# A change to a kernel

A Trainium2 kernel in raw Bass. Each change is traced through the code before it is run; then its result is given, and at the end why.

## The inputs

From the reference program:

~~~python
D_MODEL = 1024
BATCH = 1
SEQ = 256
DEPTH = 2
DEC_BATCH = 1
DEC_SEQ = 32
PAST_LEN = 256
CHUNK = 64
D_RNN = D_MODEL
RNN_BLOCKS = 16
RNN_BW = D_RNN // RNN_BLOCKS
CONV_W = 4
RG_C = 8.0
HEAD_DIM = 64
N_Q_HEADS = D_MODEL // HEAD_DIM
N_KV_HEADS = 2
GQA = N_Q_HEADS // N_KV_HEADS
WINDOW = 128
WIN_CHUNKS = WINDOW // CHUNK
ROPE_THETA = 10000.0
N_EXPERTS = 64
TOP_K = 8
N_GROUPS = 8
TOPK_GROUPS = 4
D_EXPERT = 256
D_SHARED = 256
ROUTED_SCALE = 2.5
MOE_BLOCK = 128
DN_ALPHA = (2 * DEPTH) ** 0.25
DN_BETA = (8 * DEPTH) ** -0.25
LN_EPS = 1e-5
Q_OFF = D_RNN
K_OFF = Q_OFF + N_Q_HEADS * HEAD_DIM
V_OFF = K_OFF + N_KV_HEADS * HEAD_DIM
GR_OFF = V_OFF + N_KV_HEADS * HEAD_DIM
GA_OFF = GR_OFF + D_MODEL
IN_COLS = GA_OFF + D_MODEL
kernel_name = 'hawk_swa_moe_streaming_step'
~~~

The reference program's inputs, by name, type and shape:

~~~text
x_prompt: float32 [1, 256, 1024]
x_sample: float32 [1, 32, 1024]
cache_k: float32 [2, 1, 128, 2, 64]
cache_v: float32 [2, 1, 128, 2, 64]
state_h: float32 [2, 1, 1024]
state_conv: float32 [2, 1, 3, 1024]
w_in: float32 [2, 1024, 4352]
conv_w: float32 [2, 4, 1024]
conv_b: float32 [2, 1024]
w_a: float32 [2, 16, 64, 64]
b_a: float32 [2, 1024]
w_x: float32 [2, 16, 64, 64]
b_x: float32 [2, 1024]
a_param: float32 [2, 1024]
sinks: float32 [2, 16]
w_br_rnn: float32 [2, 1024, 1024]
w_br_attn: float32 [2, 1024, 1024]
w_out: float32 [2, 1024, 1024]
ln1_g: float32 [2, 1024]
ln1_b: float32 [2, 1024]
w_router: float32 [2, 1024, 64]
e_bias: float32 [2, 64]
w1: float32 [2, 64, 1024, 256]
w3: float32 [2, 64, 1024, 256]
w2: float32 [2, 64, 256, 1024]
ws1: float32 [2, 1024, 256]
ws3: float32 [2, 1024, 256]
ws2: float32 [2, 256, 1024]
ln2_g: float32 [2, 1024]
ln2_b: float32 [2, 1024]
~~~

## The kernel

This version passes the check below. Parts that the changes do not touch are left out, as marked.

~~~python
from contextlib import ExitStack
import concourse.bass as bass
from concourse import mybir
F32 = mybir.dt.float32
F32R = mybir.dt.float32r
I32 = mybir.dt.int32
ALU = mybir.AluOpType
ACT = mybir.ActivationFunctionType
AX_X = mybir.AxisListType.X
P = 128
D = 1024
KC = D // P
TP, TS = 256, 32
T = TP + TS
TOK = [(0, 128), (128, 128), (256, 32)]
NT = len(TOK)
HD = 64
NQ = D // HD
NKV = 2
CONV_W = 4
RG_C = 8.0
NE, TOPK, NG, TOPG = 64, 8, 8, 4
EPG = NE // NG
DE = 256
ME = DE // P
ROUTED_SCALE = 2.5
SCALE = HD ** -0.5
WIN = 128
PAST = 256
CHUNK = 64
LN_EPS = 1e-5
Q_OFF, K_OFF = D, 2 * D
V_OFF = K_OFF + NKV * HD
GR_OFF = V_OFF + NKV * HD
GA_OFF = GR_OFF + D
CAP = 64
SWAP = (0, 1, 5, 6)
QUAD = 4
NQUAD = NE // QUAD
MAX_ROUNDS = -(-T // CAP)
XC = (CONV_W - 1) + TP + (CONV_W - 1) + TS
US = TP + (CONV_W - 1)
U = US + TS
V_CW, V_CB, V_BA, V_BX, V_AP, V_G1, V_B1, V_G2, V_B2, V_H0, V_CS = 0, 4, 5, 6, 7, 8, 9, 10, 11, 12, 13
NV = 16
CONSTS = dict(ident=P, upper=P, ones=P, mask=3 * P, cos=T, sin=T, iota=QUAD * CAP, pads=4, thr=MAX_ROUNDS - 1, valid=NT, blank=NT)
# ... lines 47 to 50 left out
NCONST = _n
BIG = 1.0e30
MARK = -3.0e38
Z_RNN, Z_Q, Z_K, Z_V, Z_LRU, Z_GATE, Z_OUT, Z_FILL1, Z_SH2, Z_FILL2, Z_N = 0, 8, 16, 17, 18, 34, 50, 58, 66, 74, 82
Z_HALF = Z_N // 2
Z_FIRST = KC // 2
PIECES = ([("in", 256 * j) for j in range(4)] + [("q", j) for j in range(4)] + [("in", K_OFF)]
# ... lines 58 to 60 left out
ND = len(PIECES)
D_IN, D_Q, D_KV, D_G, D_BR, D_OUT, D_ROUTER = 0, 4, 8, 9, 17, 25, 29
RING = 3
DMAS = {"q": 4, "br_attn": 2}
SLOT_INC = [sum(16 * DMAS.get(PIECES[d][0], 1) for d in range(s, ND, RING)) for s in range(RING)]
VECTOR_DMAS, CACHED_DMAS = 11, 6
EXPERTS_AFTER = (D_G, D_G + 2, D_G + 4, D_BR, D_BR + 2, D_BR + 4)
GATES_AHEAD = ((0, 1), (2, 3), (4,))
GATES_WITH = ((5, 6), (7,), (8,), (9, 10), (11,), (12, 13), (14,), (15,))
H_WITH = 2
FREE = 1
def piece_landed(L, d):
    return L * SLOT_INC[d % RING] + sum(16 * DMAS.get(PIECES[x][0], 1) for x in range(d % RING, d + 1, RING))
def z_count(L, i):
    return Z_FIRST + L * Z_HALF + i // 2
def build(nc, inp, out, depth, alpha):
    with ExitStack() as ctx:
        def sb(name, shape, dt=F32, scope=ctx):
            return scope.enter_context(nc.sbuf_tensor(name, shape, dt))
        def sem(name):
            return ctx.enter_context(nc.semaphore(name))
        ps = ctx.enter_context(nc.psum_tensor("ps", [P, 8, 512], F32))
        cst = sb("cst", [P, NCONST])
        C = {k: cst[:, C_AT[k]:C_AT[k] + w] for k, w in CONSTS.items()}
        ident = C["ident"]
        experts = sb("experts", [P, QUAD, 3, KC * DE])
        dense = sb("dense", [P, RING, KC * 256])
        xT = sb("xT", [P, KC, T])
# ... lines 89 to 112 left out
        S = sb("S", [P, 2, 2, 3 * P], scope=s1)
# ... lines 114 to 131 left out
        xh = sb("xh", [P, NT, D], F32R, scope=s2)
        xl = sb("xl", [P, NT - 1, D], F32R, scope=s2)
        s2a = ExitStack()
        tok = sb("tok", [P, NT, D], scope=s2a)
        s2a.close()
        xg = sb("xg", [P, KC, QUAD * CAP], scope=s2)
        oh = sb("oh", [P, NT, QUAD * CAP], F32R, scope=s2)
        ohT = sb("ohT", [P, 2, T], F32R, scope=s2)
        og = sb("og", [P, NT, QUAD * CAP], scope=s2)
        hid = sb("hid", [P, DE], scope=s2)
        hidT = sb("hidT", [P, ME, 2 * CAP], scope=s2)
        s2b = ExitStack()
        rt = sb("rt", [P, NT, NE], scope=s2b)
# ... lines 145 to 156 left out
        s2b.close()
        yh = sb("yh", [P, 2, D], F32R, scope=s2)
        yl = sb("yl", [P, 2, D], F32R, scope=s2)
        gsl = sb("gsl", [P, 2], scope=s2)
        ffT = sb("ffT", [P, KC, T], scope=s2)
        s2.close()
        raw = B1f[:, 0:2 * depth * P].rearrange("p (k l c) -> p k l c", k=2, l=depth)
        ident_in = sem("ident_in")
        consts_in = sem("consts_in")
        vectors_in = sem("vectors_in")
        cached_in = sem("cached_in")
        x_in = sem("x_in")
        rows_ready = sem("rows_ready")
# ... lines 170 to 175 left out
        z_ready = [sem(f"z_ready{b}") for b in range(2)]
        z_free = [sem(f"z_free{b}") for b in range(2)]
# ... lines 178 to 215 left out
        tok_act = sem("tok_act")
        tok_dve = sem("tok_dve")
        y_rows = sem("y_rows")
        var_ready = sem("var_ready")
        dev_ready = sem("dev_ready")
        norm_set = sem("norm_set")
        xh_ready = sem("xh_ready")
        xl_ready = sem("xl_ready")
        logits = sem("logits")
        score_clear = sem("score_clear")
        score_ready = sem("score_ready")
        sel_ready = sem("sel_ready")
        ranks = sem("ranks")
        rounds_set = sem("rounds_set")
        gate_ready = sem("gate_ready")
# ... lines 231 to 249 left out
        next_round = sem("next_round")
        wait_carried = {e.engine: sem(f"wait_carried{i}") for i, e in enumerate((nc.sync, nc.gpsimd, nc.tensor, nc.scalar, nc.vector))}
        block = ctx.enter_context(nc.Block())
        def wait_piece_used(eng, L, d):
# ... lines 254 to 262 left out
            elif d < D_OUT:
                eng.wait_ge(br_rnn_ready if kind == "br_rnn" else br_ready, L * KC + 2 * ((d - D_BR) // 2) + 2)
                return
            elif d < D_ROUTER:
                i = Z_OUT + 2 * (d - D_OUT) + 1
            elif kind == "router":
                eng.wait_ge(logits, L + 1)
                return
            else:
                eng.wait_ge(sh_ready, L * 2 + (1 if kind == "s1" else 2))
                return
            eng.wait_ge(z_ready[i % 2], z_count(L, i) + 1)
        def carry_wait(eng):
            eng.sem_inc(wait_carried[eng.engine], 1)
        @block.sync
        def _(sp):
            sp.dma_start(cst[:, 0:P], inp["consts"][:, 0:P]).then_inc(ident_in, 16)
            xp = inp["x_prompt"].rearrange("b (t p) d -> p (b t) d", p=P)
            sp.dma_start(tok[:, 0:2, :], xp).then_inc(x_in, 16)
            sp.dma_start(tok[0:TS, 2, :], inp["x_sample"].rearrange("b t d -> (b t) d")).then_inc(x_in, 16)
            sp.dma_start(cst[:, P:NCONST], inp["consts"][:, P:NCONST]).then_inc(consts_in, 16)
            def load_piece(L, d):
# ... lines 285 to 291 left out
                elif L > 0:
                    sp.wait_ge(z_ready[1], Z_FIRST + L * Z_HALF - (Z_N - Z_SH2 - KC) // 2)
                if kind == "q":
                    for c in range(2):
# ... lines 296 to 312 left out
            def load_w13(L, i, es):
                for e in es:
                    at = L * NE + i * QUAD + e
                    for j, w in enumerate(("w1", "w3")):
                        src = inp[w].rearrange("l e (p k) c -> (l e) p (k c)", k=KC)[bass.ds(at, 1)]
                        sp.dma_start(experts[:, e, j, :], src.rearrange("o p x -> p (o x)")).then_inc(w13_in[e], 16)
            def load_w2(L, i, u):
                for e in (2 * u, 2 * u + 1):
                    at = L * NE + i * QUAD + e
                    src = inp["w2"].rearrange("l e (m p) c -> (l e) p m c", p=P)[bass.ds(at, 1)]
                    dst = experts[:, e, 2, :].rearrange("p (m c) -> p m c", m=ME)
                    sp.dma_start(dst, src.rearrange("o p m c -> p (o m) c")).then_inc(w2_in[e], 16)
# ... lines 325 to 349 left out
        def _(pool):
# ... lines 351 to 388 left out
            yp = out["y_prompt"].rearrange("b (t p) d -> p (b t) d", p=P)
            pool.dma_start(yp, tok[:, 0:2, :]).then_inc(y_stored, 16)
            pool.dma_start(out["y_sample"].rearrange("b t d -> (b t) d"), tok[0:TS, 2, :]).then_inc(y_stored, 16)
            pool.wait_ge(y_stored, 32)
        @block.tensor
        def _(pe):
            mm, transpose = nc.tensor.matmul, nc.tensor.transpose
            def bank_of(L, i):
                pe.wait_ge(z_free[i % 2], z_count(L, i))
                return ps[:, i % 2, :]
            def over_features(bank, d, col, rhs, n):
                w = dense[:, d % RING, :].rearrange("p (k c) -> p k c", k=KC)
                for k in range(KC):
                    last = mm(bank[:, 0:n], w[:, k, col:col + P], rhs(k), start=k == 0, stop=k == KC - 1)
                return last
            def piece(L, d):
                pe.wait_ge(dense_in[d % RING], piece_landed(L, d))
            def fill_xT(wait):
                for c in range(KC):
                    wait(c)
                    for t, (at, n) in enumerate(TOK):
                        last = transpose(ps[:, c % 2, at:at + n], tok[0:n, t, c * P:c * P + P], ident[0:n, 0:n])
                    last.then_inc(z_ready[c % 2], 1)
            def to_tokens(src):
                for t, (at, n) in enumerate(TOK):
                    for h in range(2):
                        for c in range(4):
                            last = transpose(ps[0:n, 2 + 2 * t + h, c * P:c * P + P], src[:, 4 * h + c, at:at + n], ident)
                        last.then_inc(tok_ps, 1)
            for s in (w13_done, w2_done, c_full, ohT_full, hid_turned, xg_full):
                pe.sem_inc(s, FREE)
            pe.wait_ge(ident_in, 16)
            pe.wait_ge(x_in, 32)
            fill_xT(lambda c: pe.wait_ge(z_free[c % 2], c // 2) if c >= 2 else None)
            pe.wait_ge(vectors_in, VECTOR_DMAS * 16)
            pe.wait_ge(cached_in, CACHED_DMAS * 16)
            for l in range(depth):
                transpose(ps[:, 2, l * P:l * P + P], raw[:, 0, l, :], ident)
                last = transpose(ps[:, 3, l * P:l * P + P], raw[:, 1, l, :], ident)
            last.then_inc(rows_ready, 1)
            pe.wait_ge(consts_in, 16)
            done = pe.alloc_register("quads_done")
            rounds_reg = pe.alloc_register("rounds")
            pe.reg_mov(done, 0)
            for L in range(depth):
                xk = lambda k: xT[:, k, :]
                for b in range(2):
                    pe.wait_ge(z_free[b], Z_FIRST + L * Z_HALF)
                for m in range(KC):
                    if m % 2 == 0:
                        piece(L, D_IN + m // 2)
                    over_features(bank_of(L, Z_RNN + m), D_IN + m // 2, m % 2 * P, xk, T).then_inc(z_ready[m % 2], 1)
                for c in range(KC):
                    if c % 2 == 0:
                        piece(L, D_Q + c // 2)
                    over_features(bank_of(L, Z_Q + c), D_Q + c // 2, c % 2 * P, xk, T).then_inc(z_ready[c % 2], 1)
                piece(L, D_KV)
                over_features(bank_of(L, Z_K), D_KV, 0, xk, T).then_inc(z_ready[Z_K % 2], 1)
                bank = bank_of(L, Z_V)
                w = dense[:, D_KV % RING, :].rearrange("p (k c) -> p k c", k=KC)
                for t, (at, n) in enumerate(TOK):
                    for k in range(KC):
                        last = mm(bank[0:n, t * P:t * P + P], xT[:, k, at:at + n], w[:, k, P:2 * P], start=k == 0, stop=k == KC - 1)
                last.then_inc(z_ready[Z_V % 2], 1)
                pe.wait_ge(wax_in, (L + 1) * 64)
                for c in range(KC):
# ... lines 455 to 458 left out
                def gate_chunks(ms):
                    for m in ms:
                        if m % 2 == 0:
                            piece(L, D_G + m // 2)
                        over_features(bank_of(L, Z_GATE + m), D_G + m // 2, m % 2 * P, xk, T).then_inc(z_ready[m % 2], 1)
                def pair_scores(c):
                    if c == 0:
                        pe.wait_ge(s_exp, L * (KC + 1) + 1)
                    else:
                        pe.wait_ge(s_masked, L * KC + c)
                    for h in range(2):
                        lo, hi = h * HD, h * HD + HD
                        mm(ps[:, 2 + h, 0:TP], qT[lo:hi, c, P:TP], kT[lo:hi, 0:TP], start=True, stop=True)
                        last = mm(ps[:, 2 + h, TP:TP + P], qT[lo:hi, c, 0:P], kT[lo:hi, 0:P], start=True, stop=True)
                    last.then_inc(s_scores, 1)
# ... lines 474 to 507 left out
                def pair_output(c):
                    n = L * (KC + 1) + c + 1
                    pe.wait_ge(s_pT_kept, n + 1)
                    pe.wait_ge(o_ready, n)
                    for h in range(2):
                        lo, hi = h * HD, h * HD + HD
                        pt = PTa[:, c % 2, h, :]
                        mm(ps[lo:hi, 6, P:2 * P], v[:, 0, lo:hi], pt[:, 0:P], start=True, stop=False)
                        mm(ps[lo:hi, 6, P:2 * P], v[:, 1, lo:hi], pt[:, P:2 * P], start=False, stop=True)
                        last = mm(ps[lo:hi, 6, 0:P], v[:, 0, lo:hi], pt[:, 2 * P:3 * P], start=True, stop=True)
                    last.then_inc(s_o, 1)
# ... lines 519 to 537 left out
                carry_wait(pe)
                transpose(ps[0:8 * KC, 7, 0:P], st[:, :, :].rearrange("p v c -> p (v c)"), ident).then_inc(out_rows, 1)
                pe.wait_ge(h_ready, L + 1)
                for j in range(KC // 2):
                    for i, (src, sig) in enumerate(((hT, br_rnn_ready), (qT, br_ready))):
# ... lines 543 to 545 left out
                        for m in (2 * j, 2 * j + 1):
                            if m >= 2 and i == 0:
                                pe.wait_ge(br_used, L * KC + m - 1)
                            over_features(ps[:, 2 + 2 * i + m % 2, :], D_BR + 2 * j + i, m % 2 * P,
                                          lambda k: src[:, k, :], T).then_inc(sig, 1)
                pe.wait_ge(br_used, (L + 1) * KC)
                for m in range(KC):
                    if m % 2 == 0:
                        piece(L, D_OUT + m // 2)
                    over_features(bank_of(L, Z_OUT + m), D_OUT + m // 2, m % 2 * P, lambda k: mT[:, k, :], T)\
                        .then_inc(z_ready[m % 2], 1)
                for b in range(2):
                    pe.wait_ge(z_free[b], z_count(L, Z_OUT + KC))
                pe.wait_ge(out_kept, 2 * L + 2)
                to_tokens(yP)
                pe.wait_ge(tok_act, (2 * L + 1) * NT)
                pe.wait_ge(tok_dve, 2 * L + 1)
                fill_xT(lambda c: bank_of(L, Z_FILL1 + c))
                piece(L, D_ROUTER)
                for b in range(2):
                    pe.wait_ge(z_free[b], z_count(L, Z_FILL1 + KC))
                w = dense[:, D_ROUTER % RING, 0:KC * NE].rearrange("p (k c) -> p k c", k=KC)
                for t, (at, n) in enumerate(TOK):
                    for k in range(KC):
                        last = mm(ps[0:n, 2, t * NE:t * NE + NE], xT[:, k, at:at + n], w[:, k, :], start=k == 0, stop=k == KC - 1)
                last.then_inc(logits, 1)
                def shared_up(j):
                    piece(L, D_ROUTER + 1 + j)
                    for m in range(ME):
                        last = over_features(ps[:, 4 + 2 * j + m, :], D_ROUTER + 1 + j, m * P, xk, T)
                    last.then_inc(sh_ready, 1)
# ... lines 577 to 587 left out
                def shared_down():
                    d = D_ROUTER + 3
                    piece(L, d)
                    pe.wait_ge(sh_hid, (L + 1) * 2)
                    w = dense[:, d % RING, :].rearrange("p (m c) -> p m c", m=ME)
                    for c in range(KC):
                        bank = bank_of(L, Z_SH2 + c)
                        for m in range(ME):
                            last = mm(bank[:, 0:T], w[:, m, c * P:c * P + P], hs[:, m, :], start=m == 0, stop=m == ME - 1)
                        last.then_inc(z_ready[c % 2], 1)
                    for b in range(2):
                        pe.wait_ge(z_free[b], z_count(L, Z_SH2 + KC))
# ... lines 600 to 616 left out
                def up(n, u):
                    pe.wait_ge(xg_kept, n * 4 + 4)
                    pe.wait_ge(hidT_ready, FREE + n * 2 + u)
                    for e in (2 * u, 2 * u + 1):
                        pe.wait_ge(w13_in[e], (n + 1) * 32)
                    for k in range(KC):
                        for e in (2 * u, 2 * u + 1):
                            last = mm(ps[e % 2 * CAP:(e % 2 + 1) * CAP, 2, :], xg[:, k, e * CAP:e * CAP + CAP],
                                      experts[:, e, 0:2, k * DE:k * DE + DE], start=k == 0, stop=k == KC - 1)
                    last.then_inc(w13_done, 1)
                def turn(n, u):
                    pe.wait_ge(hid_ready, FREE + n * 2 + u + 1)
                    for m in range(ME):
                        last = transpose(ps[:, 2, m * P:m * P + P], hid[:, m * P:m * P + P], ident)
                    last.then_inc(hid_turned, 1)
                def down(n, u):
                    pe.wait_ge(hidT_ready, FREE + n * 2 + u + 1)
                    pe.wait_ge(yl_ready, FREE + (n * 2 + u) * 2)
                    for e in (2 * u, 2 * u + 1):
                        pe.wait_ge(w2_in[e], (n + 1) * 16)
                    for b in range(2):
                        for m in range(ME):
                            for e in (2 * u, 2 * u + 1):
                                last = mm(ps[e % 2 * CAP:(e % 2 + 1) * CAP, 3 + b, :], hidT[:, m, e % 2 * CAP:(e % 2 + 1) * CAP],
                                          experts[:, e, 2, m * D + b * 512:m * D + b * 512 + 512], start=m == 0, stop=m == ME - 1)
                        last.then_inc(w2_done, 1)
                def slots_to_tokens(n, u):
                    pe.wait_ge(og_ready, n + 1)
                    pe.wait_ge(ohT_ready, FREE + n * 2 + u)
                    for t in range(NT):
                        last = transpose(ps[:, 7, t * P:t * P + P], og[:, t, u * P:u * P + P], ident)
                    last.then_inc(ohT_full, 1)
                def combine(n, cs=range(KC)):
                    pe.wait_ge(ohT_ready, FREE + n * 2 + 2)
                    pe.wait_ge(yl_ready, FREE + n * 4 + 4)
                    for c in cs:
                        if c >= len(SWAP):
                            pe.wait_ge(c_added, FREE + n * KC + c - len(SWAP) + 1)
                        o = ps[:, SWAP[c % len(SWAP)], 0:T]
                        for u in range(2):
                            mm(o, yh[:, u, c * P:c * P + P], ohT[:, u, :], start=u == 0, stop=False)
                            last = mm(o, yl[:, u, c * P:c * P + P], ohT[:, u, :], start=False, stop=u == 1)
                        last.then_inc(c_full, 1)
# ... lines 660 to 676 left out
                def round_of(q, meanwhile=None):
                    gather(q, q)
                    up(q, 0)
                    if meanwhile:
                        meanwhile()
                    quad(q, first=True)
                    with pe.Fori(1, NQUAD - 1) as i:
                        quad(q + i)
                    quad(q + (NQUAD - 1), last=True)
                    combine(q + (NQUAD - 1))
                    pe.reg_add(done, done, NQUAD)
# ... lines 688 to 695 left out
                to_tokens(ffT)
                pe.wait_ge(tok_act, (2 * L + 2) * NT)
                pe.wait_ge(tok_dve, 2 * L + 2)
                fill_xT(lambda c: bank_of(L, Z_FILL2 + c))
            for b in range(2):
                pe.wait_ge(z_free[b], Z_FIRST + depth * Z_HALF)
            to_tokens(xT)
        @block.scalar
        def _(act):
            activation = nc.scalar.activation
            act.sem_inc(hidT_ready, FREE)
            def rows_of(w, at, n):
                act.dma_start(raw[at * KC:(at + n) * KC, 0, :, :], w).then_inc(vectors_in, 16)
            rows_of(inp["conv_w"].rearrange("l j (c p) -> (j c) l p", p=P), V_CW, CONV_W)
            for at, name in ((V_CB, "conv_b"), (V_BA, "b_a"), (V_BX, "b_x"), (V_AP, "a_param"), (V_G1, "ln1_g"),
# ... lines 711 to 713 left out
            rows_of(inp["state_conv"].rearrange("l b j (c p) -> (b j c) l p", p=P), V_CS, CONV_W - 1)
            def z_item(L, i):
                act.wait_ge(z_ready[i % 2], z_count(L, i) + 1)
                return ps[:, i % 2, :]
            for c in range(0, KC, 2):
                act.wait_ge(z_ready[0], c // 2 + 1)
                activation(xT[:, c, :], ps[:, 0, 0:T], ACT.Copy).then_inc(z_free[0], 1)
            def norm_rows(L, k):
                def root(t):
                    n = TOK[t][1]
                    act.wait_ge(var_ready, (2 * L + k) * NT + (t + 1))
                    activation(mv[0:n, t, 1:2], mv[0:n, t, 1:2], ACT.Sqrt).then_inc(dev_ready, 1)
                root(0)
                for t, (at, n) in enumerate(TOK):
                    if t < NT - 1:
                        root(t + 1)
                    act.wait_ge(norm_set, (2 * L + k) * NT + (t + 1))
                    for h in range(2) if t < NT - 1 else (1,):
                        last = activation(tok[0:n, t, 512 * h:512 * h + 512], ps[0:n, 2 + 2 * t + h, :], ACT.Identity,
                                          bias=mv[0:n, t, 0:1], scale=mv[0:n, t, 1:2])
                    last.then_inc(tok_act, 1)
            def norm_back(L, g, b, first):
                for c in range(0, KC, 2):
                    bank = z_item(L, first + c)
                    activation(xT[:, c, :], bank[:, 0:T], ACT.Identity, bias=prm_all[:, L, b * KC + c:b * KC + c + 1],
                               scale=prm_all[:, L, g * KC + c:g * KC + c + 1]).then_inc(z_free[0], 1)
            done = act.alloc_register("quads_done")
            rounds_reg = act.alloc_register("rounds")
            act.reg_mov(done, 0)
            act.wait_ge(neg_abs, 1)
            activation(small[:, 0, :, :], small[:, 0, :, :], ACT.Exp).then_inc(exp_abs, 1)
            act.wait_ge(rows_kept, 2)
            for L in range(depth):
                for m in range(KC):
                    bank = z_item(L, Z_RNN + m)
                    activation(B1[:, m, CONV_W - 1:CONV_W - 1 + TP], bank[:, 0:TP], ACT.Copy)
                    activation(B1[:, m, XC - TS:XC], bank[:, TP:T], ACT.Copy).then_inc(z_free[m % 2], 1)
                bank = z_item(L, Z_V)
                activation(v[:, 0:2, :], bank[:, 0:2 * P].rearrange("p (t c) -> p t c", t=2), ACT.Copy)
                activation(v[0:TS, 2, :], bank[0:TS, 2 * P:3 * P], ACT.Copy).then_inc(z_free[Z_V % 2], 1)
                for c in range(KC):
                    for j, (dst, b) in enumerate(((gx_, V_BX), (gl_, V_BA))):
                        bank = z_item(L, Z_LRU + 2 * c + j)
                        activation(dst[:, c, :], bank[:, 0:U], ACT.Sigmoid, bias=prm_all[:, L, b * KC + c:b * KC + c + 1])\
                            .then_inc(z_free[j], 1)
                def keep_gates(ms):
                    for m in ms:
                        bank = z_item(L, Z_GATE + m)
                        dst = gr_s[:, m, :] if m < KC else ga_s[:, m - KC, :]
                        activation(dst, bank[:, 0:T], ACT.Tanh, scale=0.5).then_inc(z_free[m % 2], 1)
                act.wait_ge(s_max, L * (KC + 1) + 1)
                for h in range(2):
# ... lines 766 to 791 left out
                def exponentials(c):
                    w = c % 2
                    act.wait_ge(s_max, L * (KC + 1) + c + 2)
                    for b, (lo, hi) in enumerate(((0, TP), (TP, TP + P))):
                        for h in range(2):
                            x = 2 * b + h
                            activation(S[:, w, h, lo:hi], S[:, w, h, lo:hi], ACT.Exp, bias=ats[:, w, 1, x:x + 1],
                                       scale=SCALE, accum_out=ats[:, w, 2, x:x + 1])
                    activation(ats[:, w, 4, :], ats[:, w, 3, :], ACT.Exp).then_inc(s_exp, 1)
                exponentials(0)
                for c in range(KC):
                    n = L * (KC + 1) + c + 1
                    w = c % 2
                    if c == H_WITH:
                        act.wait_ge(h_scan, L + 1)
                        activation(hT[:, :, 0:TP], gl_[:, :, 0:TP], ACT.Copy)
                        activation(hT[:, :, TP:T], gl_[:, :, US:U], ACT.Copy).then_inc(h_ready, 1)
                    if c == 0:
                        keep_gates(GATES_WITH[c])
# ... lines 811 to 814 left out
                    act.wait_ge(s_pT, n + 1)
                    act.wait_ge(s_o, L * (KC + 1) + max(c, 1))
                    activation(PTa[:, w, 0, :], ps[:, 4, 0:3 * P], ACT.Copy)
                    activation(PTa[:, w, 1, :], ps[:, 5, 0:3 * P], ACT.Copy).then_inc(s_pT_kept, 1)
                norm_rows(L, 0)
                norm_back(L, V_G1, V_B1, Z_FILL1)
                for t, (at, n) in enumerate(TOK):
                    act.wait_ge(tok_act, (2 * L) * NT + (t + 1))
                    if t == NT - 1:
                        act.wait_ge(tok_dve, 2 * L + 1)
                    activation(xh[0:n, t, :].rearrange("p (k f) -> p f k", k=KC),
                               tok[0:n, t, :].rearrange("p (f k) -> p f k", k=KC), ACT.Copy).then_inc(xh_ready, 1)
                act.wait_ge(logits, L + 1)
                act.wait_ge(score_clear, L + 1)
                activation(score[:, 0:2, :], ps[:, 2, 0:2 * NE].rearrange("p (t e) -> p t e", t=2), ACT.Sigmoid)
                activation(score[0:TS, 2, :], ps[0:TS, 2, 2 * NE:3 * NE], ACT.Sigmoid).then_inc(score_ready, 1)
                act.wait_ge(kv_stored, (L + 1) * 64)
                act.wait_ge(sh_ready, L * 2 + 1)
                for m in range(ME):
                    activation(hs[:, m, :], ps[:, 4 + m, 0:T], ACT.Silu).then_inc(sh_silu, 1)
                def keep_gathered(n, js=range(4)):
                    act.wait_ge(w13_done, FREE + n * 2)
                    for j in js:
                        act.wait_ge(xg_full, FREE + n * 4 + (j + 1))
                        for k in (2 * j, 2 * j + 1):
                            last = activation(xg[:, k, :], ps[:, SWAP[j], k % 2 * 256:k % 2 * 256 + 256], ACT.Identity,
                                              bias=gperm_all[:, L, 1, k:k + 1], scale=gperm_all[:, L, 0, k:k + 1])
                        last.then_inc(xg_kept, 1)
                def silu(n, u):
                    p = n * 2 + u
                    act.wait_ge(w13_done, FREE + p + 1)
                    act.wait_ge(hid_turned, FREE + p)
                    activation(hid[:, :], ps[:, 2, 0:DE], ACT.Silu).then_inc(silu_done, 1)
                def keep_hidden(n, u):
                    p = n * 2 + u
                    act.wait_ge(w2_done, FREE + p * 2)
                    act.wait_ge(hid_turned, FREE + p + 1)
                    activation(hidT[:, :, :].rearrange("p m s -> p (m s)"), ps[:, 2, 0:ME * P], ACT.Copy).then_inc(hidT_ready, 1)
                def high_part(n, u):
                    p = n * 2 + u
                    act.wait_ge(ohT_ready, FREE + p + 1)
                    act.wait_ge(c_full, FREE + n * KC)
                    for b in range(2):
                        act.wait_ge(w2_done, FREE + p * 2 + (b + 1))
                        activation(yh[:, u, 512 * b:512 * b + 512], ps[:, 3 + b, :], ACT.Identity, scale=gsl[:, u:u + 1])\
                            .then_inc(yh_ready, 1)
                def quad(n, last=False):
                    silu(n, 0)
                    keep_hidden(n, 0)
                    high_part(n, 0)
                    silu(n, 1)
                    if not last:
                        keep_gathered(n + 1, range(2))
                    keep_hidden(n, 1)
                    if not last:
                        keep_gathered(n + 1, range(2, 4))
                    high_part(n, 1)
                def round_of(q):
                    keep_gathered(q)
                    with act.Fori(0, NQUAD - 1) as i:
                        quad(q + i)
                    quad(q + (NQUAD - 1), last=True)
                    act.reg_add(done, done, NQUAD)
# ... lines 878 to 887 left out
            for t, (at, n) in enumerate(TOK):
                act.wait_ge(tok_ps, (2 * depth + 0) * 2 * NT + 2 * t + 2)
                activation(tok[0:n, t, 512:D], ps[0:n, 3 + 2 * t, :], ACT.Copy).then_inc(y_rows, 1)
        @block.vector
        def _(dve):
            V = nc.vector
            steps = [0]
            def link(ins, plain=False):
                steps[0] += 1
                ins.then_inc(own, 1)
                dve.wait_ge(own, steps[0])
                if plain:
                    carry_wait(dve)
            def z_item(L, i):
                dve.wait_ge(z_ready[i % 2], z_count(L, i) + 1)
                return ps[:, i % 2, :]
            for s in (hid_ready, yl_ready, ohT_ready, c_added):
                dve.sem_inc(s, FREE)
            for c in range(1, KC, 2):
                dve.wait_ge(z_ready[1], c // 2 + 1)
                V.tensor_copy(xT[:, c, :], ps[:, 1, 0:T]).then_inc(z_free[1], 1)
            dve.wait_ge(rows_ready, 1)
            V.tensor_copy(prm_all[:, :, :], ps[:, 2, 0:depth * P].rearrange("p (l c) -> p l c", l=depth)).then_inc(rows_kept, 1)
            V.tensor_copy(kcT_all[:, :, :], ps[:, 3, 0:depth * P].rearrange("p (l c) -> p l c", l=depth)).then_inc(rows_kept, 1)
            dve.wait_ge(rows_kept, 2)
            dve.wait_ge(consts_in, 16)
            ap = prm_all[:, :, V_AP * KC:V_AP * KC + KC]
# ... lines 915 to 917 left out
            def decay_rates():
# ... lines 919 to 930 left out
                V.tensor_scalar(c8[:, 0, :, :], p_, -RG_C, None, ALU.mult)
                V.tensor_scalar(c8[:, 1, :, :], p_, RG_C, None, ALU.mult).then_inc(decay_set, 1)
            def sink_tables():
                dve.wait_ge(cached_in, CACHED_DMAS * 16)
                for l in range(depth):
                    sk = sink_all[:, l, :].rearrange("p (h c) -> p c h", h=2)
                    V.tensor_copy(sinkP[:, l, :, 0, :], sk)
                    last = V.tensor_copy(sinkP[:, l, :, 1, :], sk)
                link(last)
                for l in range(depth):
                    for i in range(4):
                        x = slice(32 * i, 32 * i + 32)
                        last = V.tensor_copy(sinkS[x, l, :, :], sinkP[x, l, i:KC:4, 0, :].rearrange("p a h -> p h a"))
                link(last)
            def stats(L, k, eps):
                count = [(2 * L + k) * 4 * NT]
                def stat(ins, plain=False):
                    count[0] += 1
                    ins.then_inc(stat_own, 1)
                    dve.wait_ge(stat_own, count[0])
                    if plain:
                        carry_wait(dve)
                def moments(t, n):
                    for h in range(2):
                        dve.wait_ge(tok_ps, (2 * L + k) * 2 * NT + (2 * t + h + 1))
                        stat(V.bn_stats(stats_of[0:n, t, h, :], ps[0:n, 2 + 2 * t + h, :]), plain=h == 1)
                    stat(V.bn_aggr(mv[0:n, t, :], stats_of[0:n, t, :, :]))
                    V.tensor_scalar(mv[0:n, t, 1:2], mv[0:n, t, 1:2], eps, None, ALU.add).then_inc(var_ready, 1)
                def deviation(t, n):
                    dve.wait_ge(dev_ready, (2 * L + k) * NT + (t + 1))
                    stat(V.reciprocal(mv[0:n, t, 1:2], mv[0:n, t, 1:2]))
                    V.scalar_tensor_tensor(mv[0:n, t, 0:1], mv[0:n, t, 0:1], -1.0, mv[0:n, t, 1:2], ALU.mult, ALU.mult)\
                        .then_inc(norm_set, 1)
# ... lines 964 to 968 left out
                deviation(t, n)
                dve.wait_ge(norm_set, (2 * L + k + 1) * NT)
                V.tensor_scalar(tok[0:n, t, 0:512], ps[0:n, 2 + 2 * t, :], mv[0:n, t, 1:2], mv[0:n, t, 0:1],
                                ALU.mult, ALU.add).then_inc(tok_dve, 1)
            def norm_back(L, g, b, first):
                for c in range(1, KC, 2):
                    bank = z_item(L, first + c)
                    V.tensor_scalar(xT[:, c, :], bank[:, 0:T], prm_all[:, L, g * KC + c:g * KC + c + 1],
                                    prm_all[:, L, b * KC + c:b * KC + c + 1], ALU.mult, ALU.add).then_inc(z_free[1], 1)
            done = dve.alloc_register("quads_done")
            rounds_reg = dve.alloc_register("rounds")
            dve.reg_mov(done, 0)
            for L in range(depth):
                for b in range(2):
                    dve.wait_ge(z_free[b], Z_FIRST + L * Z_HALF)
                prm = prm_all[:, L, :]
                V.memset(B1[:, :, 0:CONV_W - 1], 0.0)
                cs = prm[:, V_CS * KC:(V_CS + CONV_W - 1) * KC].rearrange("p (j c) -> p c j", c=KC)
                link(V.tensor_copy(B1[:, :, CONV_W - 1 + TP:US + CONV_W - 1], cs))
                for c in range(KC):
                    dve.wait_ge(z_free[c % 2], z_count(L, Z_RNN + c) + 1)
                    w = lambda j: prm[:, (V_CW + j) * KC + c:(V_CW + j) * KC + c + 1]
                    link(V.tensor_scalar(u_[:, c, :], B1[:, c, 0:U], w(0), prm[:, V_CB * KC + c:V_CB * KC + c + 1],
# ... lines 992 to 1018 left out
                def soften(w, sinks, n):
                    m, nm, dif = ats[:, w, 0, :], ats[:, w, 1, :], ats[:, w, 3, :]
                    link(V.scalar_tensor_tensor(m, m, SCALE, sinks, ALU.mult, ALU.max))
                    link(V.tensor_scalar(nm, m, -1.0, None, ALU.mult))
                    V.tensor_tensor(dif, sinks, nm, ALU.add).then_inc(s_max, 1)
                def normalise(w, parts, n):
                    dve.wait_ge(s_exp, n)
                    den, rd = ats[:, w, 2, :], ats[:, w, 0, :]
                    link(V.tensor_tensor(den, den, ats[:, w, 4, :], ALU.add))
                    link(V.reciprocal(rd, den))
                    for x, s in enumerate(parts):
                        last = V.tensor_scalar(s, s, rd[:, x:x + 1], None, ALU.mult)
                    last.then_inc(s_norm, 1)
# ... lines 1032 to 1048 left out
                def mask_and_max(c):
                    w = c % 2
                    dve.wait_ge(s_scores, L * (KC + 1) + c + 2)
                    dve.wait_ge(s_pT, L * (KC + 1) + max(c, 1))
                    for h in range(2):
                        last = V.tensor_tensor(S[:, w, h, :], ps[:, 2 + h, 0:3 * P], C["mask"], ALU.add)
                    last.then_inc(s_masked, 1)
                    dve.wait_ge(s_masked, L * KC + c + 1)
                    V.tensor_reduce(ats[:, w, 0, 0:2], S[:, w, :, 0:TP], AX_X, ALU.max)
                    link(V.tensor_reduce(ats[:, w, 0, 2:4], S[:, w, :, TP:TP + P], AX_X, ALU.max))
                    soften(w, sinkP[:, L, c, :, :].rearrange("p b h -> p (b h)"), n)
# ... lines 1060 to 1071 left out
                def keep_output(c):
                    dve.wait_ge(s_o, L * (KC + 1) + c + 2)
                    V.tensor_copy(qT[:, c, 0:TP], ps[:, 6, 0:TP]).then_inc(o_ready, 1)
# ... lines 1075 to 1088 left out
                V.tensor_copy(st_rows[0:8 * KC, :], ps[0:8 * KC, 7, 0:P]).then_inc(out_kept, 1)
                dve.wait_ge(z_free[0], z_count(L, Z_OUT))
                dve.wait_ge(z_free[1], z_count(L, Z_OUT))
                for m in range(KC):
                    dve.wait_ge(br_rnn_ready, L * KC + m + 1)
# ... lines 1094 to 1097 left out
                for m in range(KC):
                    bank = z_item(L, Z_OUT + m)
                    V.scalar_tensor_tensor(yP[:, m, :], xT[:, m, :], 2.0 * alpha, bank[:, 0:T], ALU.mult, ALU.add)\
                        .then_inc(z_free[m % 2], 1)
                stats(L, 0, 4.0 * LN_EPS)
                dve.wait_ge(kv_stored, (L + 1) * 64)
                V.memset(score[:, 2, :], 0.0).then_inc(score_clear, 1)
                V.memset(xh[2 * TS:P, NT - 1, :].bitcast(F32), 0.0)
                norm_back(L, V_G1, V_B1, Z_FILL1)
                for t, (at, n) in enumerate(TOK):
                    dve.wait_ge(xh_ready, L * NT + t + 1)
                    low = xl[:, t, :] if t < NT - 1 else xh[TS:2 * TS, t, :]
                    V.tensor_tensor(low.rearrange("p (k f) -> p f k", k=KC),
                                    tok[0:n, t, :].rearrange("p (f k) -> p f k", k=KC),
                                    xh[0:n, t, :].bitcast(F32).rearrange("p (k f) -> p f k", k=KC), ALU.subtract)\
                        .then_inc(xl_ready, 1)
                b3 = lambda x, k: x.rearrange("p (o k) -> p o k", o=1).to_broadcast((P, NT, k))
                V.tensor_copy(gsp[:, :, 8:12], b3(C["pads"], 4))
                V.tensor_copy(tr[:, :, 4:8], b3(C["pads"], 4))
                dve.wait_ge(score_ready, L + 1)
                link(V.tensor_tensor(rt[:, :, :], score[:, :, :], b3(ebias_all[:, L, :], NE), ALU.add), plain=True)
                for t in range(NT):
                    for g in range(NG):
# ... lines 1121 to 1143 left out
                valid = C["valid"].rearrange("p (t o) -> p t o", o=1)
                V.tensor_tensor(sel[:, :, :], rt2[:, :, :], valid.to_broadcast((P, NT, NE)), ALU.mult).then_inc(sel_ready, 1)
                dve.wait_ge(sel_ready, L + 1)
                link(V.tensor_tensor(gate[:, :, :], score[:, :, :], sel[:, :, :], ALU.mult))
                link(V.tensor_reduce(rs[:, 0:NT], gate[:, :, :], AX_X, ALU.add))
                link(V.tensor_tensor(rs[:, 0:NT], rs[:, 0:NT], C["blank"], ALU.add))
                link(V.reciprocal(rs[:, 0:NT], rs[:, 0:NT]))
                rb = rs[:, 0:NT].rearrange("p (t o) -> p t o", o=1).to_broadcast((P, NT, NE))
                V.scalar_tensor_tensor(gate[:, :, :], gate[:, :, :], ROUTED_SCALE, rb, ALU.mult, ALU.mult).then_inc(gate_ready, 1)
                dve.wait_ge(ranks, L + 1)
                link(V.scalar_tensor_tensor(rank[:, :, :], ps[:, 3, 0:NT * NE].rearrange("p (t e) -> p t e", t=NT), 1.0,
                                            sel[:, :, :], ALU.add, ALU.mult))
                link(V.tensor_scalar(rank[:, :, :], rank[:, :, :], -1.0, None, ALU.add))
                link(V.tensor_copy(rank[TS:2 * TS, NT - 1, :], rank[0:TS, NT - 1, :]))
                def one_hot(n, i):
                    dve.wait_ge(xg_full, FREE + n * 4)
                    shape = (P, NT, QUAD, CAP)
                    a = C["iota"].rearrange("p (o e s) -> p o e s", o=1, e=QUAD).to_broadcast(shape)
                    b = rank[:, :, bass.ds(i * QUAD, QUAD)].rearrange("p t (e o) -> p t e o", o=1).to_broadcast(shape)
                    V.tensor_tensor(oh[:, :, :].rearrange("p t (e s) -> p t e s", e=QUAD), a, b, ALU.is_equal)\
                        .then_inc(oh_ready, 1)
                def gated(n, i):
                    dve.wait_ge(oh_ready, n + 1)
                    dve.wait_ge(ohT_full, FREE + n * 2)
                    shape = (P, NT, QUAD, CAP)
                    a = oh[:, :, :].bitcast(F32).rearrange("p t (e s) -> p t e s", e=QUAD)
                    b = gate[:, :, bass.ds(i * QUAD, QUAD)].rearrange("p t (e o) -> p t e o", o=1).to_broadcast(shape)
                    V.tensor_tensor(og[:, :, :].rearrange("p t (e s) -> p t e s", e=QUAD), a, b, ALU.mult).then_inc(og_ready, 1)
                def hidden(n, u):
                    p = n * 2 + u
                    dve.wait_ge(silu_done, p + 1)
                    V.tensor_tensor(hid[:, :], ps[:, 2, DE:2 * DE], hid[:, :], ALU.mult).then_inc(hid_ready, 1)
                def keep_turned(n, u):
                    dve.wait_ge(ohT_full, FREE + n * 2 + (u + 1))
                    V.tensor_reduce(gsl[:, u:u + 1], ps[:, 7, 0:T], AX_X, ALU.add)
                    V.tensor_scalar(ohT[:, u, :], ps[:, 7, 0:T], 0.0, None, ALU.is_gt).then_inc(ohT_ready, 1)
                def low_part(n, u):
                    p = n * 2 + u
                    for b in range(2):
                        dve.wait_ge(yh_ready, p * 2 + (b + 1))
                        x = slice(512 * b, 512 * b + 512)
                        V.scalar_tensor_tensor(yl[:, u, x], ps[:, 3 + b, :], gsl[:, u:u + 1], yh[:, u, x].bitcast(F32),
                                               ALU.mult, ALU.subtract).then_inc(yl_ready, 1)
                def add_output(n):
                    dve.wait_ge(c_added, FREE + n * KC)
                    for c in range(KC):
                        dve.wait_ge(c_full, FREE + n * KC + (c + 1))
                        V.tensor_tensor(ffT[:, c, :], ps[:, SWAP[c % len(SWAP)], 0:T], ffT[:, c, :], ALU.add).then_inc(c_added, 1)
# ... lines 1192 to 1274 left out
def kernel(**inputs):
# ... lines 1276 to 1282 left out
    inp = {k: nc.dram_tensor("in_" + k, a.shape, mybir.dt.from_np(a.dtype), kind="ExternalInput").ap() for k, a in arrays.items()}
# ... lines 1284 to 1287 left out
    out = {k: nc.dram_tensor("out_" + k, s, F32, kind="ExternalOutput").ap() for k, s in shapes.items()}
# ... lines 1289 to 1292 left out
~~~

## The check

Each version is built for the chip and then run in the instruction-level simulator with its race detector on. The run must end, and the outputs must be finite and agree with the reference within bounds. A version can fail by a data race, a semaphore race, a deadlock, NaN or inf, wrong values, a read of memory that it has not written, or a refusal by the build. The simulator fills memory that was never written with NaN and refuses most reads of bytes that still belong to an earlier tile.

## Change 1, to the kernel above

~~~diff
--- before.py
+++ after.py
@@ -35,6 +35,7 @@
 GA_OFF = GR_OFF + D
 CAP = 64
 SWAP = (0, 1, 5, 6)
+FILL = (0, 1, 4, 5, 6, 7, 2, 3)
 QUAD = 4
 NQUAD = NE // QUAD
 MAX_ROUNDS = -(-T // CAP)
@@ -135,6 +136,7 @@
         tok = sb("tok", [P, NT, D], scope=s2a)
         s2a.close()
         xg = sb("xg", [P, KC, QUAD * CAP], scope=s2)
+        lgT = xg[:, :, :].rearrange("p k s -> p (k s)")[:, 0:T]
         oh = sb("oh", [P, NT, QUAD * CAP], F32R, scope=s2)
         ohT = sb("ohT", [P, 2, T], F32R, scope=s2)
         og = sb("og", [P, NT, QUAD * CAP], scope=s2)
@@ -221,6 +223,8 @@
         norm_set = sem("norm_set")
         xh_ready = sem("xh_ready")
         xl_ready = sem("xl_ready")
+        logits_T = sem("logits_T")
+        logits_kept = sem("logits_kept")
         logits = sem("logits")
         score_clear = sem("score_clear")
         score_ready = sem("score_ready")
@@ -266,7 +270,7 @@
             elif d < D_ROUTER:
                 i = Z_OUT + 2 * (d - D_OUT) + 1
             elif kind == "router":
-                eng.wait_ge(logits, L + 1)
+                eng.wait_ge(logits_T, L + 1)
                 return
             else:
                 eng.wait_ge(sh_ready, L * 2 + (1 if kind == "s1" else 2))
@@ -405,9 +409,10 @@
                 pe.wait_ge(dense_in[d % RING], piece_landed(L, d))
             def fill_xT(wait):
                 for c in range(KC):
-                    wait(c)
+                    if c < 2:
+                        wait(c)
                     for t, (at, n) in enumerate(TOK):
-                        last = transpose(ps[:, c % 2, at:at + n], tok[0:n, t, c * P:c * P + P], ident[0:n, 0:n])
+                        last = transpose(ps[:, FILL[c], at:at + n], tok[0:n, t, c * P:c * P + P], ident[0:n, 0:n])
                     last.then_inc(z_ready[c % 2], 1)
             def to_tokens(src):
                 for t, (at, n) in enumerate(TOK):
@@ -419,9 +424,11 @@
                 pe.sem_inc(s, FREE)
             pe.wait_ge(ident_in, 16)
             pe.wait_ge(x_in, 32)
-            fill_xT(lambda c: pe.wait_ge(z_free[c % 2], c // 2) if c >= 2 else None)
+            fill_xT(lambda c: None)
             pe.wait_ge(vectors_in, VECTOR_DMAS * 16)
             pe.wait_ge(cached_in, CACHED_DMAS * 16)
+            for b in range(2):
+                pe.wait_ge(z_free[b], Z_FIRST)
             for l in range(depth):
                 transpose(ps[:, 2, l * P:l * P + P], raw[:, 0, l, :], ident)
                 last = transpose(ps[:, 3, l * P:l * P + P], raw[:, 1, l, :], ident)
@@ -562,12 +569,14 @@
                 pe.wait_ge(tok_dve, 2 * L + 1)
                 fill_xT(lambda c: bank_of(L, Z_FILL1 + c))
                 piece(L, D_ROUTER)
-                for b in range(2):
-                    pe.wait_ge(z_free[b], z_count(L, Z_FILL1 + KC))
                 w = dense[:, D_ROUTER % RING, 0:KC * NE].rearrange("p (k c) -> p k c", k=KC)
+                for k in range(KC):
+                    pe.wait_ge(z_free[k % 2], z_count(L, Z_FILL1 + k) + 1)
+                    last = mm(ps[0:NE, 0, 0:T], w[:, k, :], xT[:, k, :], start=k == 0, stop=k == KC - 1)
+                last.then_inc(logits_T, 1)
+                pe.wait_ge(logits_kept, L + 1)
                 for t, (at, n) in enumerate(TOK):
-                    for k in range(KC):
-                        last = mm(ps[0:n, 2, t * NE:t * NE + NE], xT[:, k, at:at + n], w[:, k, :], start=k == 0, stop=k == KC - 1)
+                    last = transpose(ps[0:n, 2, t * NE:t * NE + NE], lgT[0:NE, at:at + n], ident[0:NE, 0:NE])
                 last.then_inc(logits, 1)
                 def shared_up(j):
                     piece(L, D_ROUTER + 1 + j)
@@ -717,7 +726,7 @@
                 return ps[:, i % 2, :]
             for c in range(0, KC, 2):
                 act.wait_ge(z_ready[0], c // 2 + 1)
-                activation(xT[:, c, :], ps[:, 0, 0:T], ACT.Copy).then_inc(z_free[0], 1)
+                activation(xT[:, c, :], ps[:, FILL[c], 0:T], ACT.Copy).then_inc(z_free[0], 1)
             def norm_rows(L, k):
                 def root(t):
                     n = TOK[t][1]
@@ -734,7 +743,8 @@
                     last.then_inc(tok_act, 1)
             def norm_back(L, g, b, first):
                 for c in range(0, KC, 2):
-                    bank = z_item(L, first + c)
+                    act.wait_ge(z_ready[0], z_count(L, first + c) + 1)
+                    bank = ps[:, FILL[c], :]
                     activation(xT[:, c, :], bank[:, 0:T], ACT.Identity, bias=prm_all[:, L, b * KC + c:b * KC + c + 1],
                                scale=prm_all[:, L, g * KC + c:g * KC + c + 1]).then_inc(z_free[0], 1)
             done = act.alloc_register("quads_done")
@@ -818,16 +828,19 @@
                     activation(PTa[:, w, 1, :], ps[:, 5, 0:3 * P], ACT.Copy).then_inc(s_pT_kept, 1)
                 norm_rows(L, 0)
                 norm_back(L, V_G1, V_B1, Z_FILL1)
-                for t, (at, n) in enumerate(TOK):
-                    act.wait_ge(tok_act, (2 * L) * NT + (t + 1))
-                    if t == NT - 1:
-                        act.wait_ge(tok_dve, 2 * L + 1)
+                def keep_high(t):
+                    n = TOK[t][1]
                     activation(xh[0:n, t, :].rearrange("p (k f) -> p f k", k=KC),
                                tok[0:n, t, :].rearrange("p (f k) -> p f k", k=KC), ACT.Copy).then_inc(xh_ready, 1)
+                act.wait_ge(tok_act, (2 * L + 1) * NT)
+                act.wait_ge(tok_dve, 2 * L + 1)
+                keep_high(0)
+                keep_high(1)
                 act.wait_ge(logits, L + 1)
                 act.wait_ge(score_clear, L + 1)
                 activation(score[:, 0:2, :], ps[:, 2, 0:2 * NE].rearrange("p (t e) -> p t e", t=2), ACT.Sigmoid)
                 activation(score[0:TS, 2, :], ps[0:TS, 2, 2 * NE:3 * NE], ACT.Sigmoid).then_inc(score_ready, 1)
+                keep_high(2)
                 act.wait_ge(kv_stored, (L + 1) * 64)
                 act.wait_ge(sh_ready, L * 2 + 1)
                 for m in range(ME):
@@ -905,7 +918,7 @@
                 dve.sem_inc(s, FREE)
             for c in range(1, KC, 2):
                 dve.wait_ge(z_ready[1], c // 2 + 1)
-                V.tensor_copy(xT[:, c, :], ps[:, 1, 0:T]).then_inc(z_free[1], 1)
+                V.tensor_copy(xT[:, c, :], ps[:, FILL[c], 0:T]).then_inc(z_free[1], 1)
             dve.wait_ge(rows_ready, 1)
             V.tensor_copy(prm_all[:, :, :], ps[:, 2, 0:depth * P].rearrange("p (l c) -> p l c", l=depth)).then_inc(rows_kept, 1)
             V.tensor_copy(kcT_all[:, :, :], ps[:, 3, 0:depth * P].rearrange("p (l c) -> p l c", l=depth)).then_inc(rows_kept, 1)
@@ -972,7 +985,8 @@
                                 ALU.mult, ALU.add).then_inc(tok_dve, 1)
             def norm_back(L, g, b, first):
                 for c in range(1, KC, 2):
-                    bank = z_item(L, first + c)
+                    dve.wait_ge(z_ready[1], z_count(L, first + c) + 1)
+                    bank = ps[:, FILL[c], :]
                     V.tensor_scalar(xT[:, c, :], bank[:, 0:T], prm_all[:, L, g * KC + c:g * KC + c + 1],
                                     prm_all[:, L, b * KC + c:b * KC + c + 1], ALU.mult, ALU.add).then_inc(z_free[1], 1)
             done = dve.alloc_register("quads_done")
@@ -1104,13 +1118,18 @@
                 V.memset(score[:, 2, :], 0.0).then_inc(score_clear, 1)
                 V.memset(xh[2 * TS:P, NT - 1, :].bitcast(F32), 0.0)
                 norm_back(L, V_G1, V_B1, Z_FILL1)
-                for t, (at, n) in enumerate(TOK):
+                def keep_low(t):
+                    n = TOK[t][1]
                     dve.wait_ge(xh_ready, L * NT + t + 1)
                     low = xl[:, t, :] if t < NT - 1 else xh[TS:2 * TS, t, :]
                     V.tensor_tensor(low.rearrange("p (k f) -> p f k", k=KC),
                                     tok[0:n, t, :].rearrange("p (f k) -> p f k", k=KC),
                                     xh[0:n, t, :].bitcast(F32).rearrange("p (k f) -> p f k", k=KC), ALU.subtract)\
                         .then_inc(xl_ready, 1)
+                keep_low(0)
+                dve.wait_ge(logits_T, L + 1)
+                V.tensor_copy(lgT[0:NE, :], ps[0:NE, 0, 0:T]).then_inc(logits_kept, 1)
+                keep_low(1)
                 b3 = lambda x, k: x.rearrange("p (o k) -> p o k", o=1).to_broadcast((P, NT, k))
                 V.tensor_copy(gsp[:, :, 8:12], b3(C["pads"], 4))
                 V.tensor_copy(tr[:, :, 4:8], b3(C["pads"], 4))
@@ -1150,6 +1169,7 @@
                 link(V.reciprocal(rs[:, 0:NT], rs[:, 0:NT]))
                 rb = rs[:, 0:NT].rearrange("p (t o) -> p t o", o=1).to_broadcast((P, NT, NE))
                 V.scalar_tensor_tensor(gate[:, :, :], gate[:, :, :], ROUTED_SCALE, rb, ALU.mult, ALU.mult).then_inc(gate_ready, 1)
+                keep_low(2)
                 dve.wait_ge(ranks, L + 1)
                 link(V.scalar_tensor_tensor(rank[:, :, :], ps[:, 3, 0:NT * NE].rearrange("p (t e) -> p t e", t=NT), 1.0,
                                             sel[:, :, :], ALU.add, ALU.mult))
~~~

### Trace

1. Hunks in order.
- `FILL = (0, 1, 4, 5, 6, 7, 2, 3)`: PSUM bank per feature chunk of a fill.
- `lgT`: view of the first 288 floats per partition of `xg`.
- `logits_T`, `logits_kept`: new semaphores.
- `wait_piece_used`: the router piece is released on `logits_T`.
- `fill_xT`: eight banks instead of two; `wait` only for c < 2.
- First fill: no waits inside, two `z_free` waits at `Z_FIRST` after it.
- Router: product transposed into bank 0, copied to `lgT`, turned back into bank 2.
- Scalar and Vector evacuations read `FILL[c]`.
- `keep_high`, `keep_low`: the `xh`/`xl` split per token tile, tile 2 moved later on both engines.

2. First fill. c=0..7 goes to banks 0,1,4,5,6,7,2,3, each once, so no chunk needs a bank back. Scalar waits `z_ready[0] >= c // 2 + 1` and reads banks 0,4,6,2; Vector reads 1,5,7,3. The three transposes cover columns 0:128, 128:256 and 256:288 on all 128 partitions, so `0:T` is fully written. The next PE writes are banks 2 and 3 for `raw`. Are chunks 6 and 7 read out by then? `pe.wait_ge(z_free[b], Z_FIRST)` needs 4 on each semaphore, which is all four evacuations of each engine. Closed. The evacuating engines need nothing from PE beyond `z_ready`, so no cycle forms.

3. FILL1. `to_tokens(yP)` uses banks 2..7. Could c=2 overwrite bank 4 before it is normalised? PE first waits `tok_act >= (2L+1)*3` and `tok_dve >= 2L+1`. Scalar's `tok_act` covers banks 2..5 and 7; bank 6 is the Vector's last `tensor_scalar`, counted by `tok_dve`. The earlier `bn_stats` reads precede `var_ready`, on which those depend. Banks 0 and 1 keep their wait through `bank_of`, and are written once per fill. Closed.

4. Counts. For L=0 before FILL1, `z_free[0]` is 4+29=33. c=0,2,4,6 bring it to 34..37. The router waits `z_count(L, Z_FILL1 + k) + 1`: k=0 wants 34, k=2 wants 35, k=6 wants 37; k=1,3,5,7 likewise on `z_free[1]`. For L=1 every value shifts by 41. Only Scalar raises `z_free[0]` in this stretch and only Vector raises `z_free[1]`, each in its own order, so a count names its chunk. Vector's raises of both semaphores at `Z_OUT` were fully waited before `to_tokens`. The removed wait on `Z_FILL1 + KC` equals what k=6 and k=7 demand, so nothing is lost for bank 2 or for `shared_up` on banks 4..7.

5. Router product. `mm(ps[0:NE, 0, 0:T], w[:, k, :], xT[:, k, :])`: K=128, M=64, N=288, within one bank. Does k=0 hit bank 0 while Scalar reads chunk 0? `z_free[0] >= 34` comes first. One accumulation group is open in bank 0, with `start` at k=0. Other engines may be reading banks 1,4,5,6,7,2,3 meanwhile, which are different banks. Each `xT` chunk is awaited individually.

6. Copy and turn-back. Vector waits `logits_T >= L+1` and copies 64 x 288 floats; PE waits `logits_kept >= L+1`. `transpose(ps[0:n, 2, ...], lgT[0:NE, at:at + n], ident[0:NE, 0:NE])` has input [64, n], identity [64, 64] and output [n, 64], consistent with the form in `fill_xT`. Three transposes fill columns 0:192 of bank 2 without accumulating. Scalar reads 128 columns on 128 partitions and 64 columns on 32: all written. Bank 2 held chunk 6, freed at k=6. Bank 0's next writer, `gather`, is behind `logits_kept` in PE order.

7. Aliasing, the most delicate place. `tok` was allocated and released just before `xg`, so `xg` starts on `tok`: 12288 bytes of `tok` lie under `xg` (8192), `oh` (3072) and the first 1024 of `ohT`. `lgT` is bytes 0..1151, so it lies on `tok[:, 0, 0:288]`. Who still reads that? PE's fill transposes are earlier than `logits_T` in PE order, and matmuls complete in program order. Scalar's `keep_high(0)` is awaited by `keep_low(0)` through `xh_ready >= L*NT + 1`. `keep_low(0)` itself is a Vector read just ahead of the Vector write, with no completion wait on its `xl_ready`. Can the copy overwrite bytes that it has not yet read? The Trainium skill describes the Vector queue as strict FIFO with a pipeline flush between operations, and its measured hazard is a later read of earlier writes. Here the later instruction writes what the earlier one consumes, and it is the opposite order. Closed as ordered on that engine, though the detector's view of it is the residual risk.

8. `keep_high(1)`/`keep_low(1)` use bytes 4096..8191, outside `lgT`, so `keep_low(1)` after the copy is intact. `xg` is rewritten by `keep_gathered` on Scalar, after Scalar waited `logits`, which follows the PE reads of `lgT`. The gather's wait on `xl_ready` is in an omitted part.

9. Tile 2 late. Bytes 8192..12287 lie under `oh` and `ohT`. Both are written by Vector in `one_hot` and `keep_turned`, after `keep_low(2)`, with linked rank operations in between. `keep_low(2)` waits `xh_ready >= L*NT + 3`, so `keep_high(2)` has finished reading. `xh_ready` is raised in order 0,1,2. The `og` and later buffers start at byte 13568 of that area, beyond `tok`. Operands `tok[0:32]` and `xh[0:32]` start in the same quadrant.

10. Cycles. Vector: norm_back, `keep_low(0)`, `logits_T`, copy, then scores. Scalar: norm_back, `keep_high(0..1)`, `logits`. PE: z_free, `logits_T`, `logits_kept`, `logits`. Scalar's two keeps need no logits, so `xh_ready` reaches 1 and 2. `keep_high(2)` follows the sigmoid; `keep_low(2)` needs only scores and `keep_high(2)`, and precedes the wait on `ranks`. Even if PE awaits all three `xl_ready` before ranking, nothing it owes is missing. `score_clear` was raised before norm_back.

11. Router piece release. Only the eight `mm` read that dense slot, and `logits_T` is on the last one, so the next load into the slot is ordered.

12. FILL2 and next layer. The same bank pattern follows `to_tokens(ffT)` and its `tok_act`/`tok_dve` waits. Layer L+1 opens with `z_free[b] >= Z_FIRST + (L+1)*Z_HALF` for PE, all eight chunks evacuated, so banks 2..7 are free for scores. The final `to_tokens(xT)` has the same wait.

13. Weighing. No step leaves an unordered cross-engine access, a missing count or an illegal operand. The arithmetic is the same sum per logit, then an fp32 transpose. The riskiest new access is the `lgT` write over `tok` tile 0, closed by `dve.wait_ge(xh_ready, L * NT + t + 1)` inside `keep_low(0)`, Vector order and `logits_T`. The forecast is a pass.

Verdict before the run: it passes the check (chance of passing: 87 in 100).

### Result

The version failed with a data race.

~~~text
RaceCondition: Single-core race (core 0)
WRITE(xg) without proper synchronization with prior op READ(tok) which is DVE instruction #336, but this WRITE is only synchronized with DVE instructions through #335.
Prior Instruction I-7210 : DVE TensorTensor wait:S[xh_ready]>=1 out=[dt.float32r@xl_set:[[2048, 128], [1, 128], [128, 8]]] in=[dt.float32@tok_set:[[3072, 128], [1, 1024]], dt.float32@xh_set:[[3072, 128], [1, 128], [128, 8]]] op=AluOpType.subtract  update:S[xl_ready]++1
Current Instruction I-7212 : DVE TensorCopy wait:S[logits_T]>=1 out=[dt.float32@xg_set:[[2048, 64], [1, 288]]] in=[dt.float32@ps_set:[[4096, 64], [1, 288]]]  update:S[logits_kept]++1
~~~

## Trying a fix

Step 7 of the trace names this pair but closes it on Vector queue order. Prior I-7210, DVE instruction #336, is the subtract of `keep_low(0)`; it reads `tok` tile 0, 1024 floats per partition. Current I-7212 writes 288 floats of `xg` through `lgT`, which lies on `tok[:, 0, 0:288]`, and is synchronized only through #335. The added `V.tensor_copy(lgT[0:NE, :], ...)` sets it off: it waits for `logits_T`, which says nothing of I-7210, and the `xh_ready` wait covers Scalar's read alone. While `lgT` stays on `tok`, the repair has to supply completion of I-7210 before the copy. Its own `xl_ready` gives that at `L * NT + 1`, without moving `lgT` or reordering. `keep_low(1)` reads bytes outside `lgT`, and `keep_low(2)` has linked rank operations before `one_hot` writes `oh`.

~~~diff
--- before.py
+++ after.py
@@ -1128,4 +1128,5 @@
                         .then_inc(xl_ready, 1)
                 keep_low(0)
+                dve.wait_ge(xl_ready, L * NT + 1)
                 dve.wait_ge(logits_T, L + 1)
                 V.tensor_copy(lgT[0:NE, :], ps[0:NE, 0, 0:T]).then_inc(logits_kept, 1)
~~~

Each layer raises `xl_ready` three times, so `L * NT + 1` is reached exactly by `keep_low(0)`: 1 for L=0, 4 for L=1. The wait comes after that subtract and before the other raises, so it neither deadlocks nor leaves an uncounted raise unordered. The remaining risk is a second fault behind this one, in the late tile 2 or the eight-bank fill, or another raise of `xl_ready` in a left-out line. The printed counts and orders make a pass likely. Chance of passing: 85 in 100.

The patched version passed the check.

The run confirms that one completion wait ends the reported race and that no second fault showed; the patched version was not run on a chip. The patch cures the fault: `L * NT + 1` names the subtract of `keep_low(0)` exactly. It gives up any overlap of that subtract with the copy and keeps the whole change. The wait would serve equally well just after the one on `logits_T`.

## Why change 1 failed

Issue order on the Vector engine does not order a compute instruction's write after an earlier compute instruction's read; a completion wait or an explicit drain must cover the read. The rule is the checker's, as its message shows for this pair. Before the change, Scalar's `keep_gathered` wrote `xg` first, likely behind PE's wait for the split.

For the chip the matter is open: the Trainium skill's Vector engine page reports a measured stale read-after-write, which is the opposite order, and neither run shown here was on a chip.

The trace in hindsight. Step 7 reached the exact pair and closed it wrongly. It saw "no completion wait on its `xl_ready`", then ended "Closed as ordered on that engine", resting on a strict FIFO queue and a pipeline flush. FIFO issue was taken for completion.

The printed code only hints at the checker's rule. `link` follows dependent Vector instructions with `ins.then_inc(own, 1)` and `dve.wait_ge(own, steps[0])`, and `mask_and_max` waits for its own `s_masked`. Tracing `logits_T` back gives its limit: step 4's last demand, `z_free[1]` at 37 for k=7, ends at `norm_back` and excludes `keep_low(0)`.

Step 13 repeated the gap: for ordering it weighed only an "unordered cross-engine access", and it named Vector order among the closing arguments. Its pass forecast fell with step 7. The `z_free` counts of step 4 recount correctly.

To carry over. When a new view is laid over a released buffer, trace the completion wait of the new write back to every earlier reader of those bytes, readers on the same Vector queue included. Vector queue order alone does not satisfy this checker.
